# A change to a kernel

A Trainium2 kernel in raw Bass. Each change is traced through the code before it is run; then its result is given, and at the end why.

## The inputs

From the reference program:

~~~python
D_MODEL = 1024
BATCH = 1
SEQ = 512
DEPTH = 2
HEAD_DIM = 128
ROT_DIM = HEAD_DIM // 4
ROPE_THETA = 500000.0
DIL_PAIRS = ((128, 1), (512, 4), (2048, 16))
N_GROUPS = len(DIL_PAIRS)
A_HEADS = D_MODEL // HEAD_DIM
A_WIDTH = A_HEADS * HEAD_DIM
A_QKV = N_GROUPS * A_WIDTH
B_HEADS = D_MODEL // HEAD_DIM
B_KEY = 128
B_VAL = 128
B_WIDTH = B_HEADS * B_VAL
CHUNK = 64
MEM_LEN = 256
MEM_HEADS = 4
MEM_WIDTH = MEM_HEADS * HEAD_DIM
MIX_WIDTH = A_WIDTH + MEM_WIDTH
IN_A = 3 * A_QKV + MEM_WIDTH + MIX_WIDTH
IN_B = 3 * B_HEADS * B_KEY + MEM_WIDTH + MIX_WIDTH
N_A_LAYERS = (DEPTH + 1) // 2
N_B_LAYERS = DEPTH // 2
EPS = 1e-6
ATTN_SCALE = 1.0 / math.sqrt(HEAD_DIM)
GRID_W = 64
CTX_LEN = 256
HEAD_DIM_2 = 64
ROPE_BASE = 10000.0
NORM_EPS = 1e-6
NEG_INF = -1e30
Q_BLOCK = 128
DIFF_HEADS = 4
DIFF_WIDTH = DIFF_HEADS * 2 * HEAD_DIM_2
NA_HEADS = 8
NA_WIDTH = NA_HEADS * HEAD_DIM_2
NA_MAX_ROWS = 8
NA_COLS = 16
AB_Q_COLS = DIFF_WIDTH + NA_WIDTH
GQA_HEADS = 16
def setup_inputs(seed=0):
    out = dict(first_inputs(seed))
    for name, value in second_inputs(seed + 1).items():
        if name != "x":
            out[name + "_2"] = value
    return out
def setup_inputs(seed=0):
    import zlib
    import numpy as np
    out = dict(_drawn_inputs(seed))
    spreads = {}
    factors = {'q_gain_a': 8.0,
     'k_gain_a': 8.0,
     'mem_norm_gain': 8.0,
     'mem_q_gain': 8.0,
     'mem_k_gain': 8.0,
     'norm_g_2': 8.0,
     'diff_lambda_2': 23.491,
     'diff_sub_g_2': 31.535,
     'na_rpb_2': 8.0,
     'attn_sinks_2': 8.0,
     'final_g_2': 32.052}
    for name, (base, spread) in spreads.items():
        noise = np.random.default_rng([zlib.crc32(name.encode()), seed]).standard_normal(out[name].shape)
        drawn = base * np.exp(spread * noise) if base else spread * noise
        out[name] = jnp.asarray(drawn.astype(out[name].dtype))
    for name, factor in factors.items():
        out[name] = (out[name] * factor).astype(out[name].dtype)
    return out
~~~

## The kernel

This version passes the check below. Parts that the changes do not touch are left out, as marked.

~~~python
import contextlib
import math
import numpy as np
import concourse.bass as bass
from concourse import mybir
F32 = mybir.dt.float32
F32R = mybir.dt.float32r
BF16 = mybir.dt.bfloat16
I32 = mybir.dt.int32
ALU = mybir.AluOpType
ACT = mybir.ActivationFunctionType
AX = mybir.AxisListType
P = 128
D = 1024
KD = D // P
S = 512
NT = S // P
CTX = 256
NC = CTX // P
HD = 128
AH = 8
NG = 3
# ... lines 23 to 42 left out
def shape_constants():
    c = {}
    c["ident"] = np.eye(P, dtype=np.float32)
# ... lines 46 to 63 left out
    for n, L in enumerate(LEVELS):
# ... lines 65 to 92 left out
    def up(self):
        self.n += 1
        return self.sem, 1
    def at(self, k):
        return self.sem, self.start + k
# ... lines 98 to 100 left out
    def up(self):
        self.n += 16
        return self.sem, 16
    def now(self):
        return self.sem, self.n
def build(nc, A, out):
# ... lines 107 to 121 left out
    ident = sb("ident", [P, P])
# ... lines 123 to 132 left out
    psum = lambda n, shape: ctx.enter_context(nc.psum_tensor(n, shape, F32))
    proj_ps = [psum(f"proj{i}", [P, 512]) for i in range(2)]
    score_ps = [psum(f"scores{i}", [P, 1024]) for i in range(2)]
    tr_ps = psum("tr", [P, 512])
    out_ps = psum("outp", [P, 512])
    banks = proj_ps + [s_[:, h * 512:(h + 1) * 512] for s_ in score_ps for h in range(2)] + [tr_ps, out_ps]
# ... lines 139 to 165 left out
    s_qkt = signal("qk_turned")
    s_qke = signal("qk_turned_out")
# ... lines 168 to 206 left out
    for base_q, base_k, base_v in ((0, 1024, 1536), (512, 2048, 2560)):
        for p in range(4):
            job("ab", KD, 384, [(n * 128, 128, wab[:, b + p * 128:b + (p + 1) * 128])
                                for n, b in enumerate((base_q, base_k, base_v))], NT + NC)
# ... lines 211 to 229 left out
    gated_slab = [n for n, j in enumerate(jobs) if j[0] == "b"][0]
# ... lines 231 to 243 left out
    for m, (n, i) in enumerate(order):
        landings[m % 3] += 16 * (1 if n is None else len(jobs[n][3][i][2]))
        landed.append(landings[m % 3])
        if n is None:
# ... lines 248 to 253 left out
    at = {"load": 0, "hi": 0, "lo": 0, "pe_slab": 0, "act_slab": 0, "dve_slab": 0, "ada": 0}
    def load_pieces(e, upto=10 ** 6):
        while at["load"] < min(upto, len(order)):
# ... lines 257 to 262 left out
            if n is None:
# ... lines 264 to 279 left out
    def split_hi(e):
# ... lines 281 to 284 left out
        e.activation(hi, src, ACT.Copy).then_inc(*s_hi.up())
# ... lines 286 to 292 left out
    def act_slab(e):
        while at["hi"] < slab_splits[at["act_slab"]]:
# ... lines 295 to 299 left out
    def dve_slab(e):
        while at["lo"] < slab_splits[at["dve_slab"]]:
# ... lines 302 to 314 left out
    def mm3(e, dst, lhs, rhs, first, last):
        (lh, ll), (rh, rl) = lhs, rhs
        e.matmul(dst, lh, rh, start=first, stop=False)
# ... lines 318 to 344 left out
    def norm_turn(e, ntiles, scratch, rows_before, turns_before):
        e.wait_ge(*s_nrm.at(rows_before + ntiles))
        for k in range(KD):
            if turns_before:
                e.wait_ge(*s_tl.at(turns_before + k - KD + 1))
            for i in range(ntiles):
                t = e.transpose(banks[k][:, i * P:(i + 1) * P], scratch[:, i, k * P:(k + 1) * P], ident[:, :])
# ... lines 352 to 371 left out
    def rows_turn(e, y, ntiles, nchunks, before):
        for k in range(nchunks):
            if before + k >= 8:
                e.wait_ge(*s_tl.at(before + k - 7))
            for i in range(ntiles):
                t = e.transpose(banks[(before + k) % 8][:, i * P:(i + 1) * P], y[:, i, k * P:(k + 1) * P], ident[:, :])
            t.then_inc(*s_tr.up())
    def rows_hi(e, ntiles, nchunks, hi, residue, before):
# ... lines 380 to 382 left out
        for k in range(nchunks):
            e.wait_ge(*s_tr.at(before + k + 1))
            e.activation(vo(hi(k)), vi(banks[(before + k) % 8][:, 0:w]), ACT.Copy).then_inc(*s_th.up())
# ... lines 386 to 420 left out
    def dilated(st, y, ymem):
# ... lines 422 to 424 left out
        qT = [loc(f"qT{i}", [P, NG, S]) for i in range(2)]
# ... lines 426 to 451 left out
        def sp(e):
            e.dma_start(x[:, :, :], A["x"][0].rearrange("(i p) d -> p i d", p=P)).then_inc(*d_x.up())
            load_pieces(e, 3)
            e.dma_start(ident[:, :], A["ident"]).then_inc(*d_const.up())
# ... lines 456 to 475 left out
        def pe(e):
# ... lines 477 to 481 left out
            for h in range(-1, AH):
                for hp, j, half, piece, u in slots(h):
# ... lines 484 to 495 left out
                    if gi is not None:
# ... lines 497 to 499 left out
                        for i in range(NT):
                            t = e.transpose(tr_ps[:, lo_of(i)], qk_raw[gi % 2][:, i, QK_TURN[hp], :], ident[:, :])
                        t.then_inc(*s_qkt.up())
                        tr_busy = s_qke.at(2 * gi + QK_TURN[hp] + 1)
                    if piece == "S":
# ... lines 505 to 509 left out
                        e.wait_ge(*s_qke.at(2 * NG * (h + 1)))
                        e.wait_ge(*s_mask.at(RES))
                        e.matmul(sc[:, 0:512], qT[b][:, 0, lo_of(r)], kT[b][:, 0, :], start=True, stop=False)
                        t = e.matmul(sc[:, 0:512], identb[:, :], masks[:, r, 0:512], start=False, stop=True)
                        for g in (1, 2):
                            c = slice(384 + g * P, 512 + g * P)
                            e.matmul(sc[:, c], qT[b][:, g, lo_of(r)], kT[b][:, g, lo_of(r)], start=True, stop=False)
                            t = e.matmul(sc[:, c], identb[:, :], masks[:, r, c], start=False, stop=True)
                        t.then_inc(*s_sc.up())
                    if piece == "T":
                        e.wait_ge(*s_ex.at(u + 1))
                        e.wait_ge(*tr_busy)
                        for c in range(4):
                            t = e.transpose(tr_ps[:, lo_of(c)], probs[u % 2][:, lo_of(c)], ident[:, :])
                        t.then_inc(*s_pt1.up())
                        tr_busy = s_pe1.at(u + 1)
                        for c in range(2):
                            t = e.transpose(score_ps[u % 2][:, 768 + c * P:896 + c * P], probs[u % 2][:, lo_of(4 + c)], ident[:, :])
# ... lines 528 to 539 left out
        def act(e):
# ... lines 541 to 549 left out
            for h in range(-1, AH):
                for hp, j, half, piece, u in slots(h):
                    if h + 1 < AH and half == 0 and j % 4 == 0:
                        act_slab(e)
                    if h + 1 < AH and half:
                        p, i, gi, hq = (h + 1) * 12 + j, j % 4, (h + 1) * NG + j // 4, h + 1
                        e.wait_ge(*s_prod.at(p + 1))
                        if i == 0 and gi >= 2:
                            e.wait_ge(*s_qkt.at(2 * (gi - 1)))
# ... lines 559 to 561 left out
                        e.activation(raw_[:, i, :, :].rearrange("p a d -> p (a d)"), proj_ps[p % 2][:, 0:256], ACT.Copy)
                        e.activation(vv[hq % 2][:, j // 4, i, :], proj_ps[p % 2][:, 256:384], ACT.Copy).then_inc(*s_evac.up())
# ... lines 564 to 577 left out
                    if piece == "T":
# ... lines 579 to 581 left out
                        e.activation(probsT[u % 2][:, 512:768], score_ps[u % 2][:, 768:1024], ACT.Copy).then_inc(*s_pe2.up())
                    if piece == "W":
                        e.wait_ge(*s_pv.at(u + 1))
                        e.wait_ge(*s_rd.at(u + 1))
                        e.activation(y[:, u % 4, h * HD:(h + 1) * HD], out_ps[:, 0:HD], ACT.Copy, scale=ustat(u)[:, 3:4]).then_inc(*s_fin.up())
# ... lines 587 to 605 left out
        def rotate(e, gi):
# ... lines 607 to 619 left out
            for n, (src, tab) in enumerate(((x1, cos_), (x2, sin_), (x2, cos_), (x1, sin_))):
# ... lines 621 to 624 left out
        def dve(e):
# ... lines 626 to 630 left out
            e.tensor_copy(identb[:, :], ident[:, :]).then_inc(*s_ms.up())
# ... lines 632 to 638 left out
            for h in range(-1, AH):
                for hp, j, half, piece, u in slots(h):
# ... lines 641 to 649 left out
                    if gi is not None:
                        a, b, hq = QK_TURN[hp], (gi // NG) % 2, gi // NG
                        e.wait_ge(*s_qkt.at(2 * gi + a + 1))
                        if gi % NG == 0 and hq >= 2:
                            e.wait_ge(*s_sc.at(4 * (hq - 1)))
                        e.tensor_scalar((qT, kT)[a][b][:, gi % NG, :], tr_ps[:, :], gT[:, a, gi % NG:gi % NG + 1], None, ALU.mult).then_inc(*s_qke.up())
# ... lines 656 to 660 left out
                    if piece == "T":
# ... lines 662 to 664 left out
                        e.tensor_copy(probsT[u % 2][:, 0:512], tr_ps[:, :]).then_inc(*s_pe1.up())
# ... lines 666 to 677 left out
    def spread(pieces, a, b):
        pieces, out = list(pieces), {}
        for t, piece in enumerate(pieces):
# ... lines 681 to 685 left out
    def memory_and_gates(layer, ymix, ymem):
# ... lines 687 to 694 left out
        qT = [m1(f"qT{i}", [P, 2, S]) for i in range(2)]
# ... lines 696 to 718 left out
        def pe(e):
# ... lines 720 to 722 left out
            for p, (name, n, i, w) in enumerate(products()):
# ... lines 724 to 729 left out
                for half in range(2):
# ... lines 731 to 735 left out
                    if hp in MEM_TURN:
# ... lines 737 to 740 left out
                        for c in range(4):
                            src = kraw[:, c % 2, 2 * a + c // 2, :] if what == "k" else qraw[a // 2][:, c, a % 2, :]
                            t = e.transpose(tr_ps[:, c * P:(c + 1) * P], src, ident[:, :])
                        t.then_inc(*s_qkt.up())
                        tr_busy = s_qke.at(a + 1 if what == "k" else a + 3)
                    for piece, u in MEM_ATT.get(hp, ()):
                        m, ti = u // NT, u % NT
                        if piece == "S":
                            if u >= 2:
                                e.wait_ge(*s_ex.at(u - 1))
                            e.wait_ge(*s_qke.at(2 + m + 1))
                            e.matmul(score_ps[u % 2][:, 0:CTX], qT[m // 2][:, m % 2, ti * P:(ti + 1) * P], kmT[:, m, :],
                                     start=True, stop=True).then_inc(*s_sc.up())
                        if piece == "T":
# ... lines 755 to 757 left out
                            for c in range(NC):
                                t = e.transpose(score_ps[u % 2][:, 512 + c * P:640 + c * P], probs[u % 2][:, c * P:(c + 1) * P], ident[:, :])
# ... lines 760 to 767 left out
        def act(e):
# ... lines 769 to 771 left out
            for p, (name, n, i, w) in enumerate(products()):
                if i == 0:
                    act_slab(e)
                for half in range(2):
                    hp = 2 * p + half
                    if half:
                        ps = proj_ps[p % 2]
                        e.wait_ge(*s_prod.at(p + 1))
                        if name == "mkv":
                            e.activation(kraw[:, i, n, :], ps[:, 0:128], ACT.Copy)
                            e.activation(vm[:, i, n, :], ps[:, 128:256], ACT.Copy).then_inc(*s_evac.up())
                        if name == "mq":
                            if n == 1 and i == 0:
                                e.wait_ge(*s_qkt.at(2))
                            e.activation(qraw[n][:, i, :, :].rearrange("p a d -> p (a d)"), ps[:, 0:256], ACT.Copy).then_inc(*s_evac.up())
# ... lines 787 to 798 left out
                    if hp in MEM_TURN:
                        what, a = MEM_TURN[hp]
                        e.wait_ge(*s_qkt.at(a + 1 if what == "k" else a + 3))
                        dst = kmT[:, 2 * a:2 * a + 2, :].rearrange("p m t -> p (m t)") if what == "k" else qT[a // 2][:, a % 2, :]
                        e.activation(dst, tr_ps[:, :], ACT.Copy).then_inc(*s_qke.up())
                    for piece, u in MEM_ATT.get(hp, ()):
# ... lines 805 to 811 left out
                        if piece == "W":
                            e.wait_ge(*s_pv.at(u + 1))
                            e.wait_ge(*s_rd.at(u + 1))
                            e.activation(ymem[:, ti, m * HD:(m + 1) * HD], out_ps[:, 0:HD], ACT.Copy, scale=ustat(u)[:, 3:4]).then_inc(*s_fin.up())
        def dve(e):
            norm_scale(e, memx, NC, mscr, m_ss, m_tmp, 0)
            norm_lo(e, NC, gain, None, lambda k: m_hi[:, k, :], lambda k: m_lo[:, k, :], False, 0)
            for p, (name, n, i, w) in enumerate(products()):
                if i == 0:
                    dve_slab(e)
                for half in range(2):
                    hp = 2 * p + half
                    if half:
                        if name == "gate":
# ... lines 826 to 829 left out
                            for yy, lo_, hi_, off in parts:
                                if yy is ymem:
# ... lines 832 to 862 left out
    def out_projection(layer, ymix, ymem):
# ... lines 864 to 870 left out
        def pe(e):
# ... lines 872 to 874 left out
            for w, (c, i) in enumerate(tiles):
# ... lines 876 to 883 left out
        def act(e):
            rows_hi(e, NT, KD, x_hi, residue, 0)
            rows_hi(e, NT, 4, lambda k: y_hi[:, k, :], residue, KD)
            for w, (c, i) in enumerate(tiles):
# ... lines 888 to 890 left out
        def dve(e):
            rows_lo(e, NT, KD, x_hi, x_lo, residue, 0)
            rows_lo(e, NT, 4, lambda k: y_hi[:, k, :], lambda k: y_lo[:, k, :], residue, KD)
            for w, (c, i) in enumerate(tiles):
# ... lines 895 to 903 left out
    def gated(st, y):
# ... lines 905 to 909 left out
        qT = [loc(f"qT{i}", [P, S]) for i in range(2)]
# ... lines 911 to 953 left out
        of = lambda c: slice(c * P, (c + 1) * P)
# ... lines 955 to 983 left out
        def pe(e):
            norm_turn(e, NT, y, 0, 0)
            e.wait_ge(*s_tl.at(KD))
            for h in range(-1, AH):
                b, hq = h % 2, h + 1
                for s in range(12):
# ... lines 990 to 1007 left out
                    if h >= 0 and s <= LAST:
                        bank = banks[2 + s % 3]
                        q_, k_ = (X[s % 3], X[s % 3]) if s < LAST else (qT[b], kT[b])
# ... lines 1011 to 1018 left out
                        for c in range(NT):
                            t = e.matmul(bank[:, of(c)], k_[:, of(c)], q_[:, of(c)], start=True, stop=True)
                        t.then_inc(*s_lvl.up())
                    if h >= 0 and s == 8:
                        e.wait_ge(*s_kx.at(h + 1))
                        e.wait_ge(*s_vn.at(h + 1))
                        for i in range(NT - 1):
                            t = e.transpose(tr_ps[:, of(i)], kx[:, of(i)], ident[:, :])
                        t.then_inc(*s_kt.up())
                    if hq < AH and s == 9:
# ... lines 1029 to 1031 left out
                        for i in range(NT):
                            t = e.transpose(tr_ps[:, of(i)], vT[:, of(i)], ident[:, :])
                        t.then_inc(*s_vt.up())
                    if h >= 0 and s == 9:
                        e.wait_ge(*s_kn.at(h + 1))
                        e.wait_ge(*s_msk.at(8 * h + 7))
                        for c in range(NT - 1):
                            t = e.matmul(banks[2][:, of(c)], kdN[:, c, :], vN[b][:, c, :], start=True, stop=True)
                        t.then_inc(*s_stp.up())
                    if h >= 0 and s == 11:
# ... lines 1042 to 1046 left out
                        for c in range(NT):
                            t = e.matmul(out_ps[:, of(c)], attn[:, c, :], vN[b][:, c, :], start=True, stop=(c == 0))
                            if c:
                                t = e.matmul(out_ps[:, of(c)], qx[:, of(c)], state[:, c - 1, :], start=False, stop=True)
                        t.then_inc(*s_o.up())
            modulation_columns(e, 95)
        def act(e):
# ... lines 1054 to 1065 left out
            for h in range(-1, AH):
# ... lines 1067 to 1071 left out
                for s in range(12):
# ... lines 1073 to 1076 left out
                    if h >= 0:
# ... lines 1078 to 1081 left out
                        e.activation(ada_rows[n % 2][:, :], ada_ps[:, 0:P], ACT.Copy).then_inc(*s_ar.up())
                    if h >= 0 and s == LAST - 1:
# ... lines 1084 to 1086 left out
                        for c in range(NT):
                            t = e.activation(w2[:, of(c)], G[b][:, of(c)], ACT.Exp, scale=-1.0, bias=G[b][:, (c + 1) * P - 1:(c + 1) * P])
# ... lines 1089 to 1098 left out
                    if hq < AH and s == 7:
                        e.wait_ge(*s_prod.at(3 * hq + 2))
                        e.activation(vT[:, :], proj_ps[(3 * hq + 1) % 2][:, :], ACT.Copy).then_inc(*s_evac.up())
                    if h >= 0 and s == 8:
                        e.wait_ge(*s_kt.at(h + 1))
                        e.activation(flat(kdN[:, :, :]), tr_ps[:, 0:(NT - 1) * P], ACT.Copy).then_inc(*s_kn.up())
                    if hq < AH and s == 9:
                        e.wait_ge(*s_vt.at(hq + 1))
                        e.activation(flat(vN[nb][:, :, :]), tr_ps[:, :], ACT.Copy).then_inc(*s_vn.up())
                    if hq < AH and s == 11:
                        e.wait_ge(*s_prod.at(3 * hq + 3))
                        e.activation(qT[nb][:, :], proj_ps[(3 * hq + 2) % 2][:, :], ACT.Copy).then_inc(*s_evac.up())
                    if hq < AH and s in (3, 7, 11):
                        act_pump(e)
                    if h >= 0 and s == 11:
                        yv = y[:, :, h * HD:(h + 1) * HD]
                        e.wait_ge(*s_o.at(h + 1))
                        e.activation(yv, out_ps[:, :].rearrange("p (c d) -> p c d", d=HD), ACT.Copy).then_inc(*s_oe.up())
# ... lines 1117 to 1120 left out
        def dve(e):
            e.memset(ada_ps[:, 0:P], 0.0)
            e.tensor_reduce(pick[:, :], ident[:, :].rearrange("p (g r) -> p r g", r=32)[:, 0:2, :], AX.X, ALU.add).then_inc(*s_pick.up())
# ... lines 1124 to 1145 left out
            def operands(h, n):
# ... lines 1147 to 1154 left out
                e.tensor_tensor(half(X[n % 3], 1), half(qT[h % 2], 1), half(E[n % 2], 1), ALU.mult).then_inc(*s_x.up())
# ... lines 1156 to 1170 left out
            for h in range(-1, AH):
# ... lines 1172 to 1177 left out
                for s in range(12):
                    if hq < AH and s == 0:
                        dve_slab(e)
                    if h >= 0 and s <= LAST:
# ... lines 1182 to 1187 left out
                        if s + 1 == LAST:
# ... lines 1189 to 1192 left out
                            e.tensor_tensor(qx[:, :], qT[b][:, :], eG[:, :], ALU.mult).then_inc(*s_qx.up())
# ... lines 1194 to 1209 left out
                    if h >= 0 and s == 9:
# ... lines 1211 to 1214 left out
                        for c in range(1, NT - 1):
                            step(e, t)
                            t = e.scalar_tensor_tensor(state[:, c, :], state[:, c - 1, :], glast[:, c:c + 1], banks[2][:, of(c)], ALU.mult, ALU.add)
# ... lines 1218 to 1224 left out
        def pool(e):
            for batch, (a, b) in enumerate(BATCHES):
# ... lines 1227 to 1233 left out
    NTC = NT + NC
# ... lines 1235 to 1298 left out
    def mod_row_act(e, row):
        for q in range(2 * len(row)):
            e.wait_ge(*s_dmm.at(4 * q + 4))
            e.activation(row[q // 2][:, (q % 2) * 512:(q % 2 + 1) * 512], banks[q][:, :], ACT.Copy).then_inc(*s_row.up())
    def mod_row_dve(e, layer, which, n_rows, diag):
        for d in range(8 * n_rows):
            if d >= 2:
                e.wait_ge(*s_dmm.at(d - 1))
            e.tensor_scalar(diag[:, d % 2, :], ident[:, :], mod[:, layer, which, d % 8, d // 8:d // 8 + 1], None, ALU.mult).then_inc(*s_diag.up())
    def gate_product(e, n, ps, row, gtmp):
        if n >= 2:
            e.wait_ge(*s_gad.at(n - 1))
        e.tensor_tensor(gtmp[:, n % 2, 0:row.shape[-1]], ps, row, ALU.mult).then_inc(*s_evac.up())
    def add_gated(e, n, dst, gtmp):
        e.wait_ge(*s_evac.at(n + 1))
        e.tensor_tensor(dst, dst, gtmp[:, n % 2, 0:dst.shape[-1]], ALU.add).then_inc(*s_gad.up())
    def turn_angles(e, v3, i, nheads, tmp):
        v = v3.rearrange("p h (a b c) -> p h a b c", a=2, b=2)
        t3 = tmp[:, 0:nheads * HD2].rearrange("p (h c) -> p h c", c=HD2)
        w = t3.rearrange("p h (a b c) -> p h a b c", a=2, b=2)
        sv = sin2[:, i, :].rearrange("p (a b c) -> p a b c", a=2, b=2)
        e.wait_ge(s_rot.sem, s_rot.n)
        for b in range(2):
            t = e.tensor_tensor(w[:, :, :, b, :], v[:, :, :, 1 - b, :], sv[:, :, b, :].unsqueeze(1).to_broadcast([P, nheads, 2, 16]), ALU.mult)
        step(e, t)
        step(e, e.tensor_tensor(v3, v3, cos2[:, i, :].unsqueeze(1).to_broadcast([P, nheads, HD2]), ALU.mult))
        e.tensor_tensor(v3, v3, t3, ALU.add).then_inc(*s_rot.up())
    def mix_ab(y):
        st = contextlib.ExitStack()
        loc = lambda n, shape, dt=F32: sb_in(st, f"ab_{n}", shape, dt)
        ring = loc("ring", [P, 2, 2 * HD])
        vN = [loc(f"v{i}", [P, NTC, HD]) for i in range(2)]
        qkT = [loc(f"qkT{i}", [P, 2, NTC * P]) for i in range(2)]
        probs = [loc(f"probs{i}", [P, NTC * P]) for i in range(2)]
        probsT = [loc(f"probsT{i}", [P, NTC * P]) for i in range(2)]
        table = [loc(f"table{i}", [P, 14 * GRID_W]) for i in range(2)]
        tmp = table[1][:, 0:2 * HD]
        lamv = tmp.rearrange("p (a c) -> p a c", a=4)
        lam = loc("lam", [P, 4])
        subg = loc("subg", [P, HD])
        lam_init = 0.8 - 0.6 * math.exp(-0.3 * 0)
        SC = HD2 ** -0.5
        n_ss, n_tmp = nstat(0, 4 * NTC), nstat(24, 12 * NTC)
        DIFF, UNITS = 4 * NTC, 8 * NTC
        NORMS = 5 * NTC + 1
        of = lambda c: slice(c * P, (c + 1) * P)
        half = lambda a: slice(a * HD2, (a + 1) * HD2)
        wide = lambda n: n % NTC < NT
        WIDE = lambda n: NT * ((n - DIFF) // NTC) + min(n % NTC, NT) if n > DIFF else 0
        SECOND = lambda n: max(0, n - DIFF)
        def scored_at(g):
# ... lines 1350 to 1360 stand in the diff
            e.dma_start(lamv, A["diff_lambda_2"].to_broadcast([P, 4, HD2])).then_inc(*d_tab.up())
        def pe(e):
            for g in CLOCK:
                p, i, quarter = g // 4, g // 4 % NTC, g % 4
                if p < 8 * NTC:
                    if g % 24 == 0:
                        wh, wl = pe_slab(e, "ab")
                    if quarter == 0 and p >= 2:
                        e.wait_ge(*s_evac.at(p - 1))
                    ah, al = tile_of(i)
                    for k in range(2 * quarter, 2 * quarter + 2):
# ... lines 1372 to 1387 stand in the diff
                    w = NTC if wide(n) else NC
                    if n < DIFF:
                        e.wait_ge(*s_join.at(n + 1))
                    else:
                        e.wait_ge(*s_ex.at(2 * n + 2))
                    for c in range(w):
                        t = e.transpose(score_ps[0][:, of(c)], probs[0][:, of(c)], ident[:, :])
                    t.then_inc(*s_pt1.up())
                    if n >= DIFF:
                        for c in range(w):
                            t = e.transpose(score_ps[1][:, of(c)], probs[1][:, of(c)], ident[:, :])
                        t.then_inc(*s_pt2.up())
                n = scored_at(g)
                if n is not None and n < UNITS:
                    b, i = n // NTC % 2, n % NTC
                    k0, w = (0, NTC * P) if wide(n) else (S, CTX)
                    e.wait_ge(*s_qke.at(NTC * (n // NTC + 1)))
                    if n:
                        e.wait_ge(*s_pe1.at(n))
                    if SECOND(n):
                        e.wait_ge(*s_pe2.at(SECOND(n)))
                    for c0 in range(0, w, 512):
                        cw = min(512, w - c0)
                        for a in range(2):
                            t = e.matmul(score_ps[a][:, c0:c0 + cw], qkT[b][half(a), 0, of(i)], qkT[b][half(a), 1, k0 + c0:k0 + c0 + cw],
                                         start=True, stop=True)
                            if c0 + cw == w:
                                t.then_inc(*s_sc.up())
                if n is not None and n:
                    n -= 1
                    b = n // NTC % 2
                    k0, w = (0, NTC) if wide(n) else (NT, NC)
                    e.wait_ge(*s_pe1.at(n + 1))
                    if SECOND(n + 1):
                        e.wait_ge(*s_pe2.at(SECOND(n + 1)))
                    if n:
                        e.wait_ge(*s_fin.at(n))
                    for a in range(1 if n < DIFF else 2):
                        cols = slice(0, HD) if n < DIFF else half(a)
                        for c in range(w):
                            t = e.matmul(out_ps[:, cols], probsT[a][:, of(c)], vN[b][:, k0 + c, cols], start=(c == 0), stop=(c == w - 1))
                    t.then_inc(*s_pv.up())
        def act(e):
            e.wait_ge(*s_lamr.at(1))
            e.activation(lam[:, 0:2], lam[:, 0:2], ACT.Exp).then_inc(*s_lame.up())
            def weighed(n):
                u, i = n // NTC, n % NTC
                stats = ustat(n)
                e.wait_ge(*s_pv.at(n + 1))
                e.wait_ge(*s_rd.at(n + 1))
                if u < 4:
                    yv = y[:, i, u * HD:(u + 1) * HD]
                    e.activation(yv, out_ps[:, 0:HD], ACT.Copy, scale=stats[:, 3:4]).then_inc(*s_fin.up())
                    e.wait_ge(*s_fin.at(n + 1))
                    e.activation(y[:, i, DIFF_W:DIFF_W + HD], yv, ACT.Square, accum_out=n_ss[:, n:n + 1]).then_inc(*s_hsq.up())
                else:
                    for a in range(2):
                        c0 = DIFF_W + (2 * (u - 4) + a) * HD2
                        t = e.activation(y[:, i, c0:c0 + HD2], out_ps[:, half(a)], ACT.Copy, scale=stats[:, 4 * a + 3:4 * a + 4])
                    t.then_inc(*s_fin.up())
            def exponentials(n, a):
                w = NTC * P if wide(n) else CTX
                stats = ustat(n)[:, 4 * a:4 * a + 4]
                biased = n >= DIFF and wide(n)
                e.wait_ge(*s_nm.at(2 * n + a + 1))
                src = probs[a] if biased else score_ps[a]
                e.activation(probs[a][:, 0:w], src[:, 0:w], ACT.Exp, bias=stats[:, 1:2], scale=1.0 if biased else SC,
                             accum_out=stats[:, 2:3]).then_inc(*s_ex.up())
            for g in CLOCK:
                p, i = g // 4, g // 4 % NTC
                if p < 8 * NTC:
                    if g % 24 == 0:
                        act_slab(e)
                    if g % 4 == 3:
# ... lines 1462 to 1471 stand in the diff
                    if n:
                        e.wait_ge(*s_pv.at(n))
                    if n < DIFF:
                        e.wait_ge(*s_pt1.at(n + 1))
                        e.activation(probsT[0][:, 0:w], score_ps[0][:, 0:w], ACT.Copy).then_inc(*s_pe1.up())
                    else:
                        e.wait_ge(*s_pt2.at(SECOND(n + 1)))
                        e.activation(probsT[1][:, 0:w], score_ps[1][:, 0:w], ACT.Copy).then_inc(*s_pe2.up())
                n = scored_at(g)
                if n is not None:
                    if n < UNITS:
                        exponentials(n, 0)
                    if n < DIFF:
                        exponentials(n, 1)
                    if n:
                        weighed(n - 1)
                    if DIFF <= n < UNITS:
                        exponentials(n, 1)
                if p < 8 * NTC and g % 24 in (8, 16):
                    act_pump(e)
        def dve(e):
            e.wait_ge(*d_tab.now())
            step(e, e.tensor_tensor(lamv[:, 0:4:2, :], lamv[:, 0:4:2, :], lamv[:, 1:4:2, :], ALU.mult))
            e.tensor_reduce(lam[:, 0:2], lamv[:, 0:4:2, :], AX.X, ALU.add).then_inc(*s_lamr.up())
            e.wait_ge(*s_lame.at(1))
            step(e, e.tensor_tensor(lam[:, 2:3], lam[:, 1:2], lam[:, 0:1], ALU.subtract))
            e.tensor_scalar(lam[:, 2:3], lam[:, 2:3], -lam_init, None, ALU.add)
            step(e, e.tensor_scalar(subg[:, :], subg[:, :], 1.0 - lam_init, None, ALU.mult))
            def maxima(n):
                w = NTC * P if wide(n) else CTX
                for a in range(2):
                    stats = ustat(n)[:, 4 * a:4 * a + 4]
                    e.wait_ge(*s_sc.at(2 * n + a + 1))
                    step(e, e.reduce_max(stats[:, 0:1], score_ps[a][:, 0:w], AX.X))
                    e.tensor_scalar(stats[:, 1:2], stats[:, 0:1], -SC, None, ALU.mult).then_inc(*s_nm.up())
            def joined(n):
                w = NTC * P if wide(n) else CTX
                stats = ustat(n)
                e.wait_ge(*s_ex.at(2 * n + 2))
                step(e, e.reciprocal(stats[:, 7:8], stats[:, 6:7]))
                step(e, e.tensor_scalar(stats[:, 7:8], stats[:, 7:8], stats[:, 2:3], lam[:, 2:3], ALU.mult, ALU.mult))
                e.scalar_tensor_tensor(probs[0][:, 0:w], probs[1][:, 0:w], stats[:, 7:8], probs[0][:, 0:w], ALU.mult, ALU.add).then_inc(*s_join.up())
            def biased(n):
                i, o = n % NTC, (6 - 2 * (n % NTC)) * GRID_W
                pair = (n - DIFF) // NTC
                for a in range(2):
                    stats = ustat(n)[:, 4 * a:4 * a + 4]
                    e.wait_ge(d_bias.sem, 32 * (pair + 1))
                    e.wait_ge(*s_sc.at(2 * n + a + 1))
                    e.scalar_tensor_tensor(probs[a][:, 0:512], score_ps[a][:, 0:512], SC, table[a][:, o:o + S], ALU.mult, ALU.add)
# ... lines 1522 to 1525 left out
            for g in CLOCK:
                p, i = g // 4, g // 4 % NTC
                if p < 8 * NTC:
                    if g % 24 == 0:
                        dve_slab(e)
                    if g % 4 == 3 and p < DIFF and i < NT:
                        e.wait_ge(*s_evac.at(p + 1))
                        turn_angles(e, ring[:, p % 2, :].rearrange("p (h c) -> p h c", c=HD2), i, 4, tmp)
                n = turned_at(g)
                if n is not None:
# ... lines 1536 to 1544 left out
                n = scored_at(g)
                if n is not None and n < UNITS:
                    if n < DIFF:
                        maxima(n)
                        joined(n)
                    elif wide(n):
                        biased(n)
                    else:
                        maxima(n)
                    if n == NORMS:
                        e.wait_ge(*s_hsq.at(DIFF))
                        step(e, inv_rms(e, n_ss, HD, n_tmp))
                    if NORMS < n <= NORMS + 4:
                        u = n - NORMS - 1
                        yv = y[:, :, u * HD:(u + 1) * HD]
                        step(e, e.tensor_tensor(yv, yv, n_ss[:, NTC * u:NTC * (u + 1)].unsqueeze(2).to_broadcast([P, NTC, HD]), ALU.mult))
                        e.tensor_tensor(yv, yv, subg[:, :].unsqueeze(1).to_broadcast([P, NTC, HD]), ALU.mult)
                if p < 8 * NTC and g % 24 in (8, 16):
                    dve_pump(e)
        def pool(e):
            for pair in range(4):
                for a in range(2):
                    if pair == 0 and a == 1:
                        e.wait_ge(*s_rot.at(NT * 4))
                    if pair:
                        e.wait_ge(*s_srd.at(2 * NT * (pair - 1) + 2 * NT - 1 + a))
                    e.dma_start(table[a][:, :], A["bias_tab"][2 * pair + a].rearrange("p j c -> p (j c)")).then_inc(*d_bias.up())
            e.wait_ge(*d_bias.now())
        run(pe, act, dve, pool, sp)
        st.close()
    def mix_c(y):
        st = contextlib.ExitStack()
        loc = lambda n, shape, dt=F32: sb_in(st, f"c_{n}", shape, dt)
        band = loc("band", [P, 2, P], BF16)
        sinks = loc("sinks", [P, 16])
        unsink = loc("unsink", [P, 16])
        ring = loc("ring", [P, 3, 384])
        vN = [loc(f"v{i}", [P, NTC, HD2]) for i in range(2)]
        qT = [loc(f"qT{i}", [P, 3, NTC * P]) for i in range(2)]
        probs = [loc(f"probs{i}", [P, 5 * P]) for i in range(2)]
        probsT = [loc(f"probsT{i}", [P, 5 * P]) for i in range(2)]
        tmp = loc("tmp", [P, 384])
        bandf = tmp[:, 0:2 * P]
        SC = HD2 ** -0.5
        UNITS = 32
        of = lambda c: slice(c * P, (c + 1) * P)
        half = lambda a: slice(a * HD2, (a + 1) * HD2)
        def blocks_of(i):
            return [m for m in (i - 1, i, i + 1) if 0 <= m < NT] + [NT, NT + 1]
        def scored_at(g):
# ... lines 1595 to 1605 stand in the diff
            e.dma_start(bandf, A["band"]).then_inc(*d_tab.up())
        def pe(e):
            for g in CLOCK:
                p, i, quarter = g // 4, g // 4 % NTC, g % 4
                if p < 4 * NTC:
                    if g % 24 == 0:
                        wh, wl = pe_slab(e, "c")
                    if quarter == 0 and p >= 2:
                        e.wait_ge(*s_evac.at(p - 1))
                    ah, al = tile_of(i)
                    c0 = 0 if i < NT else 256
                    for k in range(2 * quarter, 2 * quarter + 2):
# ... lines 1618 to 1633 stand in the diff
                    e.wait_ge(*s_ex.at(2 * n + 2))
                    for a, done in ((0, s_pt1), (1, s_pt2)):
                        for c in range(len(blocks_of(n % NT))):
                            t = e.transpose(score_ps[a][:, of(c)], probs[a][:, of(c)], ident[:, :])
                        t.then_inc(*done.up())
                n = scored_at(g)
                if n is not None and n < UNITS:
                    b, pair, i = n // 8 % 2, n // NT % 2, n % NT
                    near = blocks_of(i)[:-2]
                    w0 = 512 - P * len(near)
                    e.wait_ge(*s_qke.at(NTC * (n // 8 + 1)))
                    if n == 0:
                        e.wait_ge(*s_tab.at(1))
                    else:
                        e.wait_ge(*s_pe1.at(n))
                        e.wait_ge(*s_pe2.at(n))
                    for a in range(2):
                        e.matmul(score_ps[a][:, w0:512], qT[b][half(a), pair, of(i)], qT[b][half(a), 2, near[0] * P:(near[-1] + 1) * P], start=True, stop=False)
                    for a in range(2):
                        e.matmul(score_ps[a][:, 512:768], qT[b][half(a), pair, of(i)], qT[b][half(a), 2, S:S + CTX], start=True, stop=True)
                    for a in range(2):
                        for m in near:
                            if m != i:
                                c0 = w0 if m < i else 512 - P
                                t = e.matmul(score_ps[a][:, c0:c0 + P], identb[:, :], band[:, 0 if m < i else 1, :], start=False,
                                             stop=(m == near[-1] or near[-1] == i))
                        t.then_inc(*s_sc.up())
                if n is not None and n:
                    n -= 1
                    b, blocks = n // 8 % 2, blocks_of(n % NT)
                    e.wait_ge(*s_pe1.at(n + 1))
                    e.wait_ge(*s_pe2.at(n + 1))
                    if n:
                        e.wait_ge(*s_fin.at(n))
                    for a in range(2):
                        for c, m in enumerate(blocks):
                            t = e.matmul(out_ps[:, half(a)], probsT[a][:, of(c)], vN[b][:, m, :], start=(c == 0), stop=(c == len(blocks) - 1))
                    t.then_inc(*s_pv.up())
        def act(e):
            for g in CLOCK:
                p, i = g // 4, g // 4 % NTC
                if p < 4 * NTC:
                    if g % 24 == 0:
                        act_slab(e)
                    if g % 4 == 3:
                        ps, row = proj_ps[p % 2], ring[:, p % 3, :]
                        e.wait_ge(*s_prod.at(p + 1))
                        if i < NT:
# ... lines 1682 to 1692 stand in the diff
                    w = P * len(blocks_of(n % NT))
                    e.wait_ge(*s_pt2.at(n + 1))
                    if n:
                        e.wait_ge(*s_pv.at(n))
                    e.activation(probsT[1][:, 0:w], score_ps[1][:, 0:w], ACT.Copy).then_inc(*s_pe2.up())
                n = scored_at(g)
                if n is not None and n < UNITS:
                    w = P * len(blocks_of(n % NT))
                    for a in range(2):
                        stats = ustat(n)[:, 4 * a:4 * a + 4]
                        e.wait_ge(*s_nm.at(2 * n + a + 1))
                        e.activation(probs[a][:, 0:w], score_ps[a][:, 768 - w:768], ACT.Exp, bias=stats[:, 1:2], scale=SC, accum_out=stats[:, 2:3]).then_inc(*s_ex.up())
                    for a in range(2):
                        stats = ustat(n)[:, 4 * a:4 * a + 4]
                        head = 4 * (n // 8) + 2 * (n // NT % 2) + a
                        t = e.activation(stats[:, 0:1], sinks[:, head:head + 1], ACT.Exp, bias=stats[:, 1:2])
                    t.then_inc(*s_snk.up())
                if n is not None and n:
                    n -= 1
                    head, stats = 4 * (n // 8) + 2 * (n // NT % 2), ustat(n)
                    e.wait_ge(*s_pv.at(n + 1))
                    e.wait_ge(*s_rd.at(n + 1))
                    for a in range(2):
                        t = e.activation(y[:, n % NT, (head + a) * HD2:(head + a + 1) * HD2], out_ps[:, half(a)], ACT.Copy, scale=stats[:, 4 * a + 3:4 * a + 4])
                    t.then_inc(*s_fin.up())
                if p < 4 * NTC and g % 24 in (8, 16):
                    act_pump(e)
        def dve(e):
            e.wait_ge(*d_tab.now())
            e.tensor_scalar(unsink[:, :], sinks[:, :], -1.0, None, ALU.mult)
            e.tensor_copy(band[:, :, :].rearrange("p a k -> p (a k)"), bandf).then_inc(*s_tab.up())
            e.wait_ge(*s_tab.at(1))
            for g in CLOCK:
                p, i = g // 4, g // 4 % NTC
                if p < 4 * NTC:
                    if g % 24 == 0:
                        dve_slab(e)
                    if g % 4 == 3 and i < NT:
                        e.wait_ge(*s_evac.at(p + 1))
                        turn_angles(e, ring[:, p % 3, :].rearrange("p (h c) -> p h c", c=HD2), i, 6, tmp)
                n = turned_at(g)
                if n is not None:
                    w = P * len(blocks_of(n % NT))
                    stats = ustat(n)
                    e.wait_ge(*s_pt1.at(n + 1))
                    if n:
                        e.wait_ge(*s_pv.at(n))
                    e.tensor_copy(probsT[0][:, 0:w], score_ps[0][:, 0:w]).then_inc(*s_pe1.up())
                    e.wait_ge(*s_snk.at(n + 1))
                    pairs = lambda c: stats.rearrange("p (a c) -> p a c", c=4)[:, :, c:c + 1]
                    step(e, e.tensor_tensor(pairs(2), pairs(2), pairs(0), ALU.add))
                    e.reciprocal(pairs(3), pairs(2)).then_inc(*s_rd.up())
                n = scored_at(g)
                if n is not None and n < UNITS:
# ... lines 1747 to 1757 left out
    def tail(layer, y, ls):
# ... lines 1759 to 1784 left out
        def out_pe(e):
            for w, (c0, c1, i) in enumerate(products):
# ... lines 1787 to 1799 left out
        def out_dve(e):
            for w, (c0, c1, i) in enumerate(products):
# ... lines 1802 to 1806 left out
        def out_pool(e):
            for w, (c0, c1, i) in enumerate(products):
# ... lines 1809 to 1814 left out
    def feed_forward(layer, with_ctx, ntiles, rows_of):
# ... lines 1816 to 1825 left out
        def steps():
            p = u = g = 0
            for part, (a, b) in enumerate(FPARTS):
                for j in range(a, b):
                    for n, span in enumerate(spans):
# ... lines 1831 to 1866 left out
        def act(e):
            for kind, part, n, i, p, g in steps():
# ... lines 1869 to 1871 left out
                if kind == "up":
# ... lines 1873 to 1882 left out
                    e.activation(gh[:, n, c0:c0 + width], h_, ACT.Copy).then_inc(*s_th.up())
# ... lines 1884 to 2006 left out
~~~

## The check

Each version is built for the chip and then run in the instruction-level simulator with its race detector on. The run must end, and the outputs must be finite and agree with the reference within bounds. A version can fail by a data race, a semaphore race, a deadlock, NaN or inf, wrong values, a read of memory that it has not written, or a refusal by the build. The simulator fills memory that was never written with NaN and refuses most reads of bytes that still belong to an earlier tile.

## Change 1, to the kernel above

~~~diff
--- before.py
+++ after.py
@@ -1350,11 +1350,13 @@
             return (g - 25) // 4 if g >= 25 and (g - 25) % 4 == 0 else None
         def turned_at(g):
             return (g - 28) // 4 if g >= 28 and (g - 28) % 4 == 0 and (g - 28) // 4 < UNITS else None
-        def tile_turned_at(g):
-            if 24 <= g <= 32 * NTC and g % 24 == 0:
-                return g // 4 - 1
-            p = (g - 7) // 4
-            return p if g >= 7 and (g - 7) % 4 == 0 and p % NTC < NTC - 1 and p < 8 * NTC else None
+        def tiles_turned_at(g):
+            if g % 4 or not 8 <= g <= 32 * NTC:
+                return ()
+            p = g // 4 - 2
+            if p % NTC == NTC - 2:
+                return p, p + 1
+            return (p,) if p % NTC < NTC - 2 else ()
         CLOCK = range(26 + 4 * UNITS)
         def sp(e):
             e.dma_start(subg[:, :], A["diff_sub_g_2"].to_broadcast([P, HD])).then_inc(*d_tab.up())
@@ -1372,16 +1374,16 @@
                         t = mm3(e, proj_ps[p % 2][:, 0:384], (ah(k), al(k)), (wh[:, k, :], wl[:, k, :]), k == 0, k == KD - 1)
                     if quarter == 3:
                         t.then_inc(*s_prod.up())
-                m = tile_turned_at(g)
-                if m is not None:
+                for m in tiles_turned_at(g):
+                    at_once = m % NTC == NTC - 1
                     if m < DIFF and m % NTC < NT:
                         e.wait_ge(*s_rot.at(NT * (m // NTC) + m % NTC + 1))
                     else:
                         e.wait_ge(*s_evac.at(m + 1))
                     if m:
-                        e.wait_ge(*s_qke.at(m))
+                        e.wait_ge(*s_qke.at(m - 1 if at_once else m))
                     for c in range(2):
-                        t = e.transpose(tr_ps[:, of(c)], ring[:, m % 2, of(c)], ident[:, :])
+                        t = e.transpose(tr_ps[:, of(2 * at_once + c)], ring[:, m % 2, of(c)], ident[:, :])
                     t.then_inc(*s_qkt.up())
                 n = turned_at(g)
                 if n is not None:
@@ -1462,10 +1464,11 @@
                         e.wait_ge(*s_prod.at(p + 1))
                         e.activation(ring[:, p % 2, :], proj_ps[p % 2][:, 0:256], ACT.Copy)
                         e.activation(vN[p // NTC % 2][:, i, :], proj_ps[p % 2][:, 256:384], ACT.Copy).then_inc(*s_evac.up())
-                m = tile_turned_at(g)
-                if m is not None:
-                    e.wait_ge(*s_qkt.at(m + 1))
-                    e.activation(qkT[m // NTC % 2][:, :, of(m % NTC)], tr_ps[:, 0:256].rearrange("p (m t) -> p m t", t=P), ACT.Copy).then_inc(*s_qke.up())
+                turned = tiles_turned_at(g)
+                if turned:
+                    e.wait_ge(*s_qkt.at(turned[-1] + 1))
+                for c, m in enumerate(turned):
+                    e.activation(qkT[m // NTC % 2][:, :, of(m % NTC)], tr_ps[:, c * 256:c * 256 + 256].rearrange("p (m t) -> p m t", t=P), ACT.Copy).then_inc(*s_qke.up())
                 n = turned_at(g)
                 if n is not None:
                     w = NTC * P if wide(n) else CTX
@@ -1595,11 +1598,13 @@
             return (g - 25) // 3 if g >= 25 and (g - 25) % 3 == 0 else None
         def turned_at(g):
             return (g - 27) // 3 if g >= 27 and (g - 27) % 3 == 0 and (g - 27) // 3 < UNITS else None
-        def tile_turned_at(g):
-            if g >= 24 and g % 24 == 0 and g <= 96:
-                return g // 4 - 1
-            p = (g - 7) // 4
-            return p if g >= 7 and (g - 7) % 4 == 0 and p % NTC < NTC - 1 and p < 4 * NTC else None
+        def tiles_turned_at(g):
+            if g % 3 or not 9 <= g <= 16 * NTC:
+                return ()
+            if g % 24 == 0:
+                return g // 4 - 2, g // 4 - 1
+            p = g // 4 - 2 if (g // 4 - 2) * 4 + 9 >= g else g // 4 - 1
+            return (p,) if p % NTC < NT and (4 * p + 9) // 3 * 3 == g else ()
         CLOCK = range(26 + 3 * UNITS)
         def sp(e):
             e.dma_start(sinks[:, :], A["attn_sinks_2"].to_broadcast([P, 16])).then_inc(*d_tab.up())
@@ -1618,16 +1623,16 @@
                         t = mm3(e, proj_ps[p % 2][:, c0:384], (ah(k), al(k)), (wh[:, k, c0:384], wl[:, k, c0:384]), k == 0, k == KD - 1)
                     if quarter == 3:
                         t.then_inc(*s_prod.up())
-                m = tile_turned_at(g)
-                if m is not None:
+                for m in tiles_turned_at(g):
+                    at_once = m % NTC == NTC - 1
                     if m % NTC < NT:
                         e.wait_ge(*s_rot.at(NT * (m // NTC) + m % NTC + 1))
                     else:
                         e.wait_ge(*s_evac.at(m + 1))
                     if m:
-                        e.wait_ge(*s_qke.at(m))
+                        e.wait_ge(*s_qke.at(m - 1 if at_once else m))
                     for c in range(0 if m % NTC < NT else 2, 3):
-                        t = e.transpose(tr_ps[:, of(c)], ring[:, m % 3, of(c)], ident[:, :])
+                        t = e.transpose(tr_ps[:, of(c + at_once)], ring[:, m % 3, of(c)], ident[:, :])
                     t.then_inc(*s_qkt.up())
                 n = turned_at(g)
                 if n is not None:
@@ -1682,11 +1687,12 @@
                             e.activation(row[:, 0:256], ps[:, 0:256], ACT.Copy)
                         e.activation(row[:, 256:384].rearrange("p (a c) -> p a c", a=2), ps[:, 256:320].unsqueeze(1).to_broadcast([P, 2, HD2]), ACT.Copy)
                         e.activation(vN[p // NTC % 2][:, i, :], ps[:, 320:384], ACT.Copy).then_inc(*s_evac.up())
-                m = tile_turned_at(g)
-                if m is not None:
-                    first = 0 if m % NTC < NT else 2
-                    e.wait_ge(*s_qkt.at(m + 1))
-                    e.activation(qT[m // NTC % 2][:, first:3, of(m % NTC)], tr_ps[:, first * P:384].rearrange("p (m t) -> p m t", t=P),
+                turned = tiles_turned_at(g)
+                if turned:
+                    e.wait_ge(*s_qkt.at(turned[-1] + 1))
+                for m in turned:
+                    first, at_once = 0 if m % NTC < NT else 2, m % NTC == NTC - 1
+                    e.activation(qT[m // NTC % 2][:, first:3, of(m % NTC)], tr_ps[:, (first + at_once) * P:(3 + at_once) * P].rearrange("p (m t) -> p m t", t=P),
                                  ACT.Copy).then_inc(*s_qke.up())
                 n = turned_at(g)
                 if n is not None:
~~~

### Trace

1. Hunks in order.
 - mix_ab scheduler: `tile_turned_at` becomes `tiles_turned_at`, returning a tuple of tiles at g%4==0.
 - mix_ab `pe`: a loop over the tuple; the last tile of a six goes to `tr_ps` columns 256:512 and waits `s_qke.at(m - 1)`; `ring`, `s_rot`, `s_evac`, `s_qkt` are touched.
 - mix_ab `act`: one wait on `s_qkt`, then one copy per tile into `qkT`, each raising `s_qke`.
 - mix_c scheduler: the same idea at g%3==0.
 - mix_c `pe`: the last tile goes to `tr_ps` 384:512.
 - mix_c `act`: reads `(first + at_once) * P:(3 + at_once) * P`, one `s_qkt` wait, copies into `qT`.

2. mix_ab coverage. NTC=6, NT=4, so 48 tiles and `32 * NTC`=192. g=8 gives p=0, (0,). g=12, 16, 20 give 1, 2, 3. g=24 gives p=4, so (4, 5). g=28 gives p=5, so (). g=32 gives 6. g=188 gives (45,), g=192 gives (46, 47). CLOCK ends at 217. Every tile comes once and in rising order, so `s_qkt` and `s_qke` counts stay equal to the tile number plus one.

3. Is tile 5 ready at g=24? Its products finish with `s_prod` at PE g=23; ACT evacuates it at g=23 with `s_evac` reaching 6, and ACT reaches g=24 later. PE at g=24 waits `s_evac.at(6)`, whose producer needs PE work only up to g=23. No cycle. Rotated tiles: m=3 waits `s_rot.at(4)`, raised by DVE at g=15, while PE asks at g=20.

4. Could the two-slot `ring` be overwritten early, now that turning moved from 4p+7 to 4p+8? ACT writes tile p+2 in the same slot at g=4p+11. ACT itself waits `s_qkt.at(p+1)` at 4p+8, earlier in its queue. Tile 2 in slot 0: written at g=11, tile 0 waited at 8. Tile 5, slot 1: g=23, tile 3 waited at 20. Tile 6, slot 0: g=27, tile 4 covered by `s_qkt.at(6)` at 24. Tile 7, slot 1: g=31, tile 5 covered by the same wait. DVE's in-place rotation reaches ACT through `s_rot`, then PE, then `s_qkt`. Closed.

5. `tr_ps` at g=24. PE m=4 waits `s_qke.at(4)`, so tile 3's copy is finished; it writes 0:256. m=5 has `at_once` True, waits `s_qke.at(4)` and writes `of(2)`, `of(3)`, which is 256:512. Does PE write this bank while ACT reads it, the PSUM collision the Trainium skill describes per bank and quadrant? ACT does not read either half until `e.wait_ge(*s_qkt.at(turned[-1] + 1))`, value 6, raised by m=5's last transpose. Both halves are complete, since matmuls complete in issue order as the skill states. Tile 6 at g=32 waits `s_qke.at(6)`, raised only after both copies. A wait of 5 there would by itself have been too little, but 6 is what `if m` gives for m=6.

6. Columns in the copy: c=0 reads 0:256 for m=4, c=1 reads 256:512 for m=5; each is [P, 2, 128] after the rearrange, matching `qkT[...][:, :, of(m % NTC)]`. `tr_ps` is [P, 512] fp32, one bank, so 512 is its edge and in bounds. Fp32 activation from PSUM to SBUF is legal.

7. mix_ab readers. Scores n=0 at g=25 wait `s_qke.at(6)`; ACT raises it at g=24. n=6 at g=49 needs 12, tiles 10 and 11 at 48. n=42 at g=193 needs 48, raised at 192. Reuse of `qkT[0]`: unit 5's scores are at PE g=45; tile 12 is turned at g=56 and its copy waits a later PE transpose. Safe.

8. Tile turning now shares g with `turned_at` (28+4n). Can this make a cycle? PE does tiles, then unit transposes; ACT waits the tile's `s_qkt`, then `s_pt1` or `s_pt2`: the same order. The PE tile waits reach back to smaller g for ACT and DVE, and unit waits `s_join` and `s_ex` belong to g-3. No wait points forward. The banks differ: `tr_ps` against `score_ps`. DVE lines 1536 to 1544 are left out, but they are not changed and no printed DVE line in this stage touches `tr_ps`.

9. mix_c coverage, 24 tiles, limit 96. g=9: p=0, 9>=9, tile 0. g=12: p=1, 13>=12, 13//3*3=12, tile 1. g=15: 13<15, so p=2, 17//3*3=15, tile 2. g=18: p=3, 21 is not 18, (). g=21: tile 3. g=24: (4, 5). g=27: p=5, excluded by `p % NTC < NT`. g=30: p=6, 33 is not 30. g=33, 36, 39, 45: tiles 6, 7, 8, 9. g=48: (10, 11). The period 24 in g is six tiles and is a multiple of 3 and 4, so the pattern repeats; g=93 gives 21, g=96 gives (22, 23). None is lost, doubled or out of order.

10. mix_c readiness and slots. Evacuations are at 4p+3: 3, 7, 11, 15, 19, 23, against turns at 9, 12, 15, 21, 24, 24. The three-slot ring is rewritten at 4p+15: tile 3 at g=15 after tile 0's wait at 9; tile 5 at 23 after tile 2's at 15; tile 6 at 27 after tile 3's at 21; tile 7 at 31 after tile 4's; tile 8 at 35 after tile 5's. At g=15 ACT evacuates tile 3, then waits `s_qkt.at(3)`; PE issues tile 3's last product before tile 2's transpose, so the order agrees.

11. mix_c columns. m=4: c=2, `of(2)`, read at (2+0)*128:384. m=5: c=2, destination `of(3)`, source `ring[:, 2, of(2)]`, read 384:512. PE and ACT agree. Tiles 0 to 3 use 0:384 with `at_once` False. PE m=5 waits `s_qke.at(4)`, while ACT holds off until `s_qkt.at(6)`; tile 6 waits `s_qke.at(6)`. Scores n=0 (g=25), 8 (49), 16 (73), 24 (97) need 6, 12, 18, 24, raised at 24, 48, 72, 96. `qT[0]` is last read by n=7 at g=46 and rewritten from g=57; `qT[1]` is last read at g=70 and rewritten from 81.

12. Semaphores. In both stages `s_qkt` still rises only on PE and `s_qke` only on ACT, by one per tile, so no wait can be met by a rival increment. The removed per-tile `s_qkt` wait is replaced by a stronger one. No buffer is added, and both stages' printed users of the old function name are converted.

13. The forecast is a pass. The riskiest access is the unguarded-looking second transpose into the shared `tr_ps` bank at g=24; ACT's single wait on the pair's last `s_qkt` value, together with the next tile's `s_qke.at(m)`, closes it. The residue of risk lies in left-out lines.

Verdict before the run: it passes the check (chance of passing: 93 in 100).

### Result

The version passed the check. It also gave the right result on a Trainium2 chip.

## Why change 1 passed

A near version deadlocked:

~~~text
DeadlockException: Deadlock detected!
simulate(): machine quiescent with 36 timeline(s) still parked — deadlock:
  core 0 I-26291: parked on SemWait { wait: SyncWait { sync_type: semaphore, id: 126, ant_name: Some("qk_turned_out"), wait_mode: sem_ge_imm, wait_value: Some(113), wait_reg: None }, receive_overhead_ns: 29 }
  core 0 I-27869: parked on SemWait { wait: SyncWait { sync_type: semaphore, id: 125, ant_name: Some("qk_turned"), wait_mode: sem_ge_imm, wait_value: Some(114), wait_reg: None }, receive_overhead_ns: 8 }
[cut]
~~~

From that version to this one (the hunks that bear on the fault; one other is left out):

~~~diff
--- before.py
+++ after.py
@@ -1599,11 +1599,11 @@
         def turned_at(g):
             return (g - 27) // 3 if g >= 27 and (g - 27) % 3 == 0 and (g - 27) // 3 < UNITS else None
-        def tile_turned_at(g):
-            if g >= 24 and g % 24 == 0 and g <= 96:
-                return g // 4 - 1
-            p = -(-g // 4) - 2
-            while p >= 0 and (4 * p + 7 + 2) // 3 * 3 > g:
-                p -= 1
-            return p if p >= 0 and (4 * p + 7 + 2) // 3 * 3 == g and p % NTC < NTC - 1 and p < 4 * NTC else None
+        def tiles_turned_at(g):
+            if g % 3 or not 9 <= g <= 16 * NTC:
+                return ()
+            if g % 24 == 0:
+                return g // 4 - 2, g // 4 - 1
+            p = g // 4 - 2 if (g // 4 - 2) * 4 + 9 >= g else g // 4 - 1
+            return (p,) if p % NTC < NT and (4 * p + 9) // 3 * 3 == g else ()
         CLOCK = range(26 + 3 * UNITS)
         def sp(e):
@@ -1624,6 +1624,6 @@
                     if quarter == 3:
                         t.then_inc(*s_prod.up())
-                m = tile_turned_at(g)
-                if m is not None:
+                for m in tiles_turned_at(g):
+                    at_once = m % NTC == NTC - 1
                     if m % NTC < NT:
                         e.wait_ge(*s_rot.at(NT * (m // NTC) + m % NTC + 1))
@@ -1631,7 +1631,7 @@
                         e.wait_ge(*s_evac.at(m + 1))
                     if m:
-                        e.wait_ge(*s_qke.at(m))
+                        e.wait_ge(*s_qke.at(m - 1 if at_once else m))
                     for c in range(0 if m % NTC < NT else 2, 3):
-                        t = e.transpose(tr_ps[:, of(c)], ring[:, m % 3, of(c)], ident[:, :])
+                        t = e.transpose(tr_ps[:, of(c + at_once)], ring[:, m % 3, of(c)], ident[:, :])
                     t.then_inc(*s_qkt.up())
                 n = turned_at(g)
@@ -1688,9 +1688,10 @@
                         e.activation(row[:, 256:384].rearrange("p (a c) -> p a c", a=2), ps[:, 256:320].unsqueeze(1).to_broadcast([P, 2, HD2]), ACT.Copy)
                         e.activation(vN[p // NTC % 2][:, i, :], ps[:, 320:384], ACT.Copy).then_inc(*s_evac.up())
-                m = tile_turned_at(g)
-                if m is not None:
-                    first = 0 if m % NTC < NT else 2
-                    e.wait_ge(*s_qkt.at(m + 1))
-                    e.activation(qT[m // NTC % 2][:, first:3, of(m % NTC)], tr_ps[:, first * P:384].rearrange("p (m t) -> p m t", t=P),
+                turned = tiles_turned_at(g)
+                if turned:
+                    e.wait_ge(*s_qkt.at(turned[-1] + 1))
+                for m in turned:
+                    first, at_once = 0 if m % NTC < NT else 2, m % NTC == NTC - 1
+                    e.activation(qT[m // NTC % 2][:, first:3, of(m % NTC)], tr_ps[:, (first + at_once) * P:(3 + at_once) * P].rearrange("p (m t) -> p m t", t=P),
                                  ACT.Copy).then_inc(*s_qke.up())
                 n = turned_at(g)
~~~

The place that could most easily have broken is tile 4 of each six in `mix_c`. By `(4 * p + 9) // 3 * 3` it falls on g=24, where tile 5 is due too. The line that keeps it right is `return g // 4 - 2, g // 4 - 1`, which gives (4, 5).

The near version's `mix_c` still took `return g // 4 - 1` at g=24. Its other branch gives tiles 0, 1, 2, 3 at g=9, 12, 15, 21, and tile 4's formula, (16+9)//3*3 = 24, is met by no other g. Tile 4 was never turned.

PE then reached m=5 with `e.wait_ge(*s_qke.at(m))`, value 5, after only four copies. ACT waited at `s_qkt.at(m + 1)`, value 6, for the transpose behind PE's wait.

The message fits: `qk_turned_out` 113 and `qk_turned` 114 are 108+5 and 108+6. The start of 108 agrees with 48 turns in `dilated`, 6 in each of two memory stages (inferred from `s_qke.at(a + 3)`), and 48 in `mix_ab`.

The deciding rule is in the code: each wait counts tile numbers, so every tile must be turned exactly once, in order. The pair also holds: m=5 waits for `m - 1`, writes `of(c + at_once)`, and ACT reads neither half before `s_qkt.at(turned[-1] + 1)`.

The trace in hindsight. Step 9 decided it: it ran the `mix_c` scheduler by hand and found (4, 5) at g=24 with none lost, the very property the near version lacked. Steps 5 and 11 closed the sharing of the `tr_ps` bank. Step 8 rested partly on left-out DVE lines of `mix_ab`; they are unchanged, and the pass, with a right result on the chip, leaves no doubt open there. The readiness and ring-slot questions of steps 3, 4 and 10 are settled by the same runs.

To carry over. When a scheduler function is rewritten to place tiles on a coarser clock, and the waits use the tile number as a count, list the tile for every slot of one period and look for two tiles falling on one slot while the function returns only one.
